# A change to a kernel

A Trainium2 kernel in raw Bass. Each change is traced through the code before it is run; then its result is given, and at the end why.

## The inputs

From the reference program:

~~~python
D_MODEL = 1024
BATCH = 1
SEQ = 512
DEPTH = 1
CTX_LEN = 256
GRID_W = 64
F_GROUPS = 4
F_GROUP_DIM = 128
F_DIM = F_GROUPS * F_GROUP_DIM
NQK_HEADS = 4
NV_HEADS = 8
DK = 128
DV = 128
QK_DIM = NQK_HEADS * DK
V_DIM = NV_HEADS * DV
QKV_DIM = 2 * QK_DIM + V_DIM
CONV_K = 3
CHUNK = 64
BETA_OFF = QKV_DIM
A_OFF = BETA_OFF + 2 * NV_HEADS
GDN_IN_COLS = A_OFF + 2 * NV_HEADS
Z_OFF = GDN_IN_COLS
F_OFF = Z_OFF + V_DIM
GA_OFF = F_OFF + F_DIM
GB_OFF = GA_OFF + D_MODEL
IN_COLS = GB_OFF + D_MODEL
N_EXPERTS = 32
TOP_K = 4
D_EXPERT = D_MODEL
SWIGLU_ALPHA = 1.702
SWIGLU_LIMIT = 7.0
MOE_BLOCK = 128
EPS = 1e-6
DEPTH_2 = 2
HEAD_DIM = 64
NA_HEADS = 4
SW_HEADS = 6
SW_KV_HEADS = 2
AX_HEADS = 6
AX_KV_HEADS = 2
MIX_WIDTH = (NA_HEADS + SW_HEADS + AX_HEADS) * HEAD_DIM
NA_WIN_ROWS = 8
NA_WIN_COLS = 16
SW_RADIUS = 128
BLOCK = 128
T5_BUCKETS = 32
T5_MAX_DIST = 128
ROPE_THETA = 10000.0
FFN_HIDDEN = ((8 * D_MODEL + 3 * 256 - 1) // (3 * 256)) * 256
IN_WIDTH = sum(IN_SPLITS)
def setup_inputs(seed=0):
    out = dict(first_inputs(seed))
    for name, value in second_inputs(seed + 1).items():
        if name != "x":
            out[name + "_2"] = value
    return out
def setup_inputs(seed=0):
    import zlib
    import numpy as np
    out = dict(_drawn_inputs(seed))
    spreads = {}
    factors = {'ctx': 8.0,
     'c_ctx': 8.0,
     'norm1_g': 3.558,
     'gdn_norm_g': 5.773,
     'b_router': 5.091,
     'b_gate': 8.0,
     'b_up': 8.0,
     'b_down': 8.0,
     'g_attn_2': 8.0,
     'rpb_na_2': 7.161,
     'sink_sw_2': 8.0,
     't5_table_2': 8.0,
     'gq_ax_2': 8.0,
     'gk_ax_2': 8.0,
     'g_group_2': 8.0,
     'g_ffn_2': 8.0,
     'g_final_2': 5.451}
    for name, (base, spread) in spreads.items():
        noise = np.random.default_rng([zlib.crc32(name.encode()), seed]).standard_normal(out[name].shape)
        drawn = base * np.exp(spread * noise) if base else spread * noise
        out[name] = __import__('jax').numpy.asarray(drawn.astype(out[name].dtype))
    for name, factor in factors.items():
        out[name] = (out[name] * factor).astype(out[name].dtype)
    return out
~~~

## The kernel

This version passes the check below. Parts that the changes do not touch are left out, as marked.

~~~python
from contextlib import ExitStack
import numpy as np
import concourse.bass as bass
from concourse import mybir
F32 = mybir.dt.float32
F32R = mybir.dt.float32r
I32 = mybir.dt.int32
U32 = mybir.dt.uint32
ACT = mybir.ActivationFunctionType
ALU = mybir.AluOpType
AX = mybir.AxisListType
P = 128
D = 1024
KD = D // P
SEQ = 512
NT = SEQ // P
# ... lines 17 to 19 left out
ROWS = SEQ // GRID_W
EPS = 1e-6
BANK = 512
NQK, NV, DH = 4, 8, 128
QKV = (2 * NQK + NV) * DH
# ... lines 25 to 30 left out
NE, TOPK = 32, 4
# ... lines 32 to 34 left out
LO_ROW = 32
LAYERS = 2
HD = 64
NA_H, SW_H, AX_H, KV_H = 4, 6, 6, 2
# ... lines 39 to 46 left out
        self.hi, self.lo = hi, lo
# ... lines 48 to 52 left out
    nc.tensor.matmul(out, lhs.hi, rhs.hi, start=start, stop=False)
    nc.tensor.matmul(out, lhs.hi, rhs.lo, start=False, stop=False)
    return nc.tensor.matmul(out, lhs.lo, rhs.hi, start=False, stop=stop)
# ... lines 56 to 59 left out
        self.nc, self.name, self.sems, self.rings, self.pool_dma = nc, name, sems, rings, pool_dma
# ... lines 61 to 76 left out
    def sb(self, name, shape, dtype=F32):
        return self.stack.enter_context(self.nc.sbuf_tensor(f"{self.name}_{name}", shape, dtype))
# ... lines 79 to 90 left out
def mod_stage(nc, g, I, C):
    R, RAW, RP = 2, 5, 3
# ... lines 93 to 95 left out
    with Stage(nc, "m1", ["small", "silu", "shi", "slo", "fold", "cols", "colsa", "colsb", "free", "done", "hi", "lo", "zero", "x"], [("w", RAW)], [("norms", 1)]) as st:
# ... lines 97 to 103 left out
        WP = pair(st.sb, "WP", [P, RP, HK, BANK])
        wv = w_mod.rearrange("(p k) n -> p k n", k=KD)
        blk = st.block()
        def column(v):
            return v.rearrange("(p k) -> p k", k=KD)
# ... lines 109 to 176 left out
                    nc.vector.tensor_tensor(WP.lo[:, i % RP], W[:, i % RAW], WP.hi[:, i % RP].bitcast(F32), ALU.subtract).then_inc(s["lo"], 1)
# ... lines 178 to 271 left out
        self.before = [sum(steps[:i]) for i in range(len(steps) + 1)]
# ... lines 273 to 293 left out
            nc.vector.tensor_scalar(acc, piece, scalar, None, ALU.mult).then_inc(s["done"], 1)
        else:
            dve.wait_ge(s["done"], n - stream.pre)
            nc.vector.scalar_tensor_tensor(out=acc, in0=piece, scalar=scalar, in1=acc, op0=ALU.mult, op1=ALU.add).then_inc(s["done"], 1)
# ... lines 298 to 339 left out
def norm_stage(nc, g, name, src, tiles, gain, shift, dst, rows_out=None, begin=None, load=None, known=False, ahead=None, then=None):
    T = tiles * P
    F = 4
    split = isinstance(dst, Pair)
    with Stage(nc, name, ["sq", "rt", "rs", "xn", "tr", "full", "hia", "hid", "lo", "st", "ah"]) as st:
# ... lines 345 to 348 left out
        rs = st.sb("rs", [P, tiles])
        xn = st.sb("xn", [P, tiles, D])
        full = st.sb("full", [P, F, SEQ])
# ... lines 352 to 357 left out
        def _(act):
            def high(k):
                act.wait_ge(s["full"], k + 1)
                nc.scalar.copy(dst.hi[:, k, :], full[:, k % F, 0:T]).then_inc(s["hia"], 1)
# ... lines 362 to 380 left out
                nc.vector.reciprocal(rs[:, :], rt[:, 0:tiles]).then_inc(s["rs"], tiles)
# ... lines 382 to 386 left out
                nc.vector.tensor_scalar(xn[:, t, :], src[:, t, :], rs[:, t:t + 1], None, ALU.mult).then_inc(s["xn"], 1)
# ... lines 388 to 391 left out
                        nc.vector.tensor_copy(dst.hi[:, k, :], full[:, k % F, 0:T]).then_inc(s["hid"], 1)
# ... lines 393 to 395 left out
                    nc.vector.tensor_tensor(dst.lo[:, k, :], full[:, k % F, 0:T], dst.hi[:, k, :].bitcast(F32), ALU.subtract).then_inc(s["lo"], 1)
# ... lines 397 to 419 left out
                sp.wait_ge(s["st"], 16 * tiles)
class TileRoots:
# ... lines 422 to 426 left out
        self.rs = st.sb("nrs", [P, NT])
        self.bias = st.sb("nsb", [P, NT])
# ... lines 429 to 436 left out
    def root(self, act, t):
        nc, g, s = self.nc, self.g, self.s
        if t == 0:
            act.wait_ge(s["nsq"], NT)
        nc.scalar.activation(self.junk, g.x[:, t, BANK:D], ACT.Square, accum_out=g.ss[:, t:t + 1]).then_inc(s["nsr"], 1)
        act.wait_ge(s["nsr"], t + 1)
        act.wait_ge(s["nsb"], 1)
        nc.scalar.activation(g.root[:, t:t + 1], g.ss[:, t:t + 1], ACT.Sqrt, bias=self.bias[:, t:t + 1], scale=1.0 / D).then_inc(s["nrt"], 1)
    def reciprocal(self, dve, t):
        dve.wait_ge(self.s["nrt"], t + 1)
        self.nc.vector.reciprocal(self.rs[:, t:t + 1], self.g.root[:, t:t + 1]).then_inc(self.s["nrs"], 1)
        dve.wait_ge(self.s["nrs"], t + 1)
# ... lines 449 to 452 left out
class TileNorm(TileRoots):
# ... lines 454 to 457 left out
        self.gain, self.shift, self.dst, self.banks = gain, shift, dst, banks
        self.xn = lent[:, 0:2 * D].rearrange("p (b n) -> p b n", n=D)
        self.full = lent[:, 2 * D:4 * D].rearrange("p (b k n) -> p b k n", b=2, n=P)
    def column(self, t, k):
        return self.g.PS[:, self.banks[t][k // self.HALF], (k % self.HALF) * P:(k % self.HALF + 1) * P]
    def low(self, t):
        return slice(None), slice(0, self.HALF), slice(t * P, (t + 1) * P)
    def high(self, t):
        return slice(None), slice(self.HALF, KD), slice(t * P, (t + 1) * P)
    def turn(self, pe, t):
        pe.wait_ge(self.s["nxn"], t + 1)
        if t >= 2:
            pe.wait_ge(self.s["nfa"], t - 1)
            pe.wait_ge(self.s["nfd"], t - 1)
        for n in range(KD):
            k = n // 2 + self.HALF * (n % 2)
            last = self.nc.tensor.transpose(self.column(t, k), self.xn[:, t % 2, k::KD], self.g.ident[:, :])
        last.then_inc(self.s["ntr"], 1)
    def scaled(self, dve, t):
        self.reciprocal(dve, t)
        if t >= 2:
            dve.wait_ge(self.s["ntr"], t - 1)
        self.nc.vector.tensor_scalar(self.xn[:, t % 2, :], self.g.x[:, t, :], self.rs[:, t:t + 1], None, ALU.mult).then_inc(self.s["nxn"], 1)
    def columns_act(self, act, t):
        nc, s, full = self.nc, self.s, self.full[:, t % 2]
# ... lines 483 to 492 left out
    def columns_dve(self, dve, t):
        nc, s, full = self.nc, self.s, self.full[:, t % 2]
# ... lines 495 to 500 left out
    def lows(self, dve, t):
        nc, s, full = self.nc, self.s, self.full[:, t % 2]
# ... lines 503 to 522 left out
class TileOut(TileRoots):
# ... lines 524 to 528 left out
    def turn(self, pe, t):
        pass
# ... lines 531 to 563 left out
def linear_stage(nc, g, name, lhs, kc, tiles, nchunks, who, evac, stream, following=None, extra=None, after=None, residual=None, side=None,
# ... lines 565 to 570 left out
    with Stage(nc, name, ["piece", "mm", "hi", "done", "act", "dve", "ex", "after", "t", "sq", "ah"] + (mods.sems if mods else []) + side.sems + (norm.sems if norm else [])) as st:
        s = st.s
        own, pre = int(first is not None), stream.pre
        WP = pair(st.sb, "WP", [P, RP - own, 2, BANK])
# ... lines 575 to 719 left out
                    nc.vector.tensor_tensor(w.lo, like(ring.slot(n, stream.sources[n]), w.hi), w.hi.bitcast(F32), ALU.subtract).then_inc(s["done"], 1)
# ... lines 721 to 764 left out
        self.nc, self.g, self.oT, self.gain = nc, g, oT, gain
# ... lines 766 to 791 left out
        self.nc, self.g, self.y, self.dst, self.end = nc, g, y, dst, pieces
# ... lines 793 to 819 left out
def qkv_stage(nc, g, I, uT, uTc, qkvT, scratch, W, taps):
    NM, R, RP, SL = QKV // P, 2, 3, 3
# ... lines 822 to 829 left out
    with Stage(nc, "qkv", ["hi", "lo", "small", "tw", "cw", "zero", "mm", "pad", "tap", "con", "silu",
# ... lines 831 to 833 left out
        WP = pair(st.sb, "WP", [P, RP, KD, P])
# ... lines 835 to 868 left out
        def scaled(n):
            return qkvT[:, n // 2, (n % 2) * HALF:(n % 2 + 1) * HALF]
# ... lines 871 to 1053 left out
        def _(dve):
# ... lines 1055 to 1058 left out
            def scale(n):
# ... lines 1060 to 1139 left out
def scan_stage(nc, g, qkvT, oacc, uT, kept, sums, ybuf):
# ... lines 1141 to 1145 left out
    with Stage(nc, "sc", ["ld", "ldq", "abs", "e", "er", "kk", "kq", "L", "A1", "A2", "qd", "bv", "p0", "xm", "x0", "lm",
# ... lines 1147 to 1277 left out
        def _(pe):
# ... lines 1279 to 1290 left out
            def turn(n, b):
                pe.wait_ge(s["L"], 16 * n + (16 if b else 8))
                if n > 1 and b >= 2:
                    pe.wait_ge(s["S"], 16 * (n - 2) + 4 * b + 4)
                if n and want(n - 1) and b >= 2:
                    pe.wait_ge(s["A2"], 4 * (n - 1 - NC) + 2 * (b - 1))
                for j in range(4):
                    last = nc.tensor.transpose(PS4[:, 2 * b + 1, j, :], L(n)[:, b, j, :], g.ident[:, :])
                last.then_inc(s["p0"], 1)
# ... lines 1300 to 1485 left out
def by_token_stage(nc, g, qkvT, uT, kept, sums):
    with Stage(nc, "bt", ["tr", "act", "dve"]) as st:
# ... lines 1488 to 1491 left out
        def place(n):
            c, q = groups[n]
            return g.ktok[:, c] if q == 0 else qkvT[:, NQK + 4 * q:NQK + 4 * q + 4, c * P:(c + 1) * P]
# ... lines 1495 to 1522 left out
def fourier_stage(nc, g, w_in, dft_feat, dft_seq, uT, FT, following, o, rows):
    with Stage(nc, "fft", ["cs", "cl", "rows", "hi", "lo", "mm", "half", "sg", "zero", "fold", "g", "ga", "o", "oh", "sq", "ss", "rt", "rc"], [("w", NG)]) as st:
        s = st.s
        W = st.sb("W", [P, NG, KD, P])
        WP = pair(st.sb, "WP", [P, NG, KD, P])
# ... lines 1528 to 1591 left out
        def _(act):
# ... lines 1593 to 1598 left out
            def high(gr):
                act.wait_ge(s["o"], gr + 1)
                nc.scalar.copy(FT.hi[:, gr, :].rearrange("p (m e) -> p e m", e=2), g.PS[:, gr, :].rearrange("p (e m) -> p e m", e=2)).then_inc(s["oh"], 1)
# ... lines 1602 to 1624 left out
        def _(dve):
# ... lines 1626 to 1636 left out
            def low(gr):
                dve.wait_ge(s["oh"], gr + 1)
                nc.vector.tensor_tensor(FT.lo[:, gr, :].rearrange("p (m e) -> p e m", e=2), g.PS[:, gr, :].rearrange("p (e m) -> p e m", e=2),
                                        FT.hi[:, gr, :].rearrange("p (m e) -> p e m", e=2).bitcast(F32), ALU.subtract)
            for gr in range(NG):
                dve.wait_ge(s["hi"], gr + 1)
                nc.vector.tensor_tensor(WP.lo[:, gr], W[:, gr], WP.hi[:, gr].bitcast(F32), ALU.subtract).then_inc(s["lo"], 1)
# ... lines 1644 to 1660 left out
def first_half(nc, g, I, C, scratch):
    def into(stack):
        return lambda name, shape, dtype=F32: stack.enter_context(nc.sbuf_tensor(name, shape, dtype))
# ... lines 1664 to 1673 left out
    with ExitStack() as big:
# ... lines 1675 to 1700 left out
            g.S = sb("S", [P, 2 * NV, DH])
# ... lines 1702 to 1724 left out
        with ExitStack() as m4:
            gb = into(m4)("gb", [P, NT, D])
            oT = pair(into(m4), "oT", [P, NV, SEQ])
            with ExitStack() as m5:
                ga = into(m5)("ga", [P, 2, BANK])
                def gate_out(e, c, t, bank):
                    dst = ga[:, t % 2, :] if c < 4 else gb[:, t, (c % 2) * BANK:(c % 2 + 1) * BANK]
# ... lines 1732 to 1746 left out
def shape_tables():
    i = np.arange(P)
    ident = np.eye(P, dtype=np.float32)
# ... lines 1750 to 1767 left out
    scale = 1.0 / np.sqrt(SEQ * P)
# ... lines 1769 to 1776 left out
    def sb(name, shape, dtype=F32):
        return ctx.enter_context(nc.sbuf_tensor(name, shape, dtype))
    g = Shared()
    g.PS = ctx.enter_context(nc.psum_tensor("PS", [P, 8, BANK], F32))
# ... lines 1781 to 1786 left out
    g.ident = sb("ident", [P, P])
# ... lines 1788 to 1791 left out
    g.gain = sb("gain", [P, 2, 2, KD])
# ... lines 1793 to 1795 left out
    g.root = sb("root", [P, NT])
# ... lines 1797 to 1805 left out
        m.modcol, m.gain, m.gate = (modcol2, gain2, g.gates[:, 2:4, :]) if i == 1 else (g.modcol, g.gain, g.gates[:, 0:2, :])
# ... lines 1807 to 1820 left out
def router_stage(nc, g, I, r, xrows, gain, shift):
    NS = NT * TOPK
    with Stage(nc, "rt", ["ldw", "ldc", "rs", "xn", "st", "tr", "ha", "hd", "mm", "lgT", "lt", "lg", "v8", "i8", "idf", "nv", "ex", "rc", "oh", "mask",
                          "pos", "nb", "sc", "dst", "pr", "sl", "slu", "int", "pf", "ob", "obt", "op", "tab", "cmp", "eid", "tre"]) as st:
        s = st.s
        rs = st.sb("rs", [P, NT])
        xn = st.sb("xn", [P, NT, D])
# ... lines 1828 to 1871 left out
        def _(pe):
# ... lines 1873 to 1896 left out
            nc.tensor.matmul(g.PS[0:1, 4, 0:P], eid[:, :], g.ident[:, :], start=True, stop=True).then_inc(s["tre"], 1)
            for t in range(NT):
                pe.wait_ge(s["obt"], t + 1)
                pe.wait_ge(s["op"], t + 1)
                for k in range(TOPK):
                    last = nc.tensor.matmul(g.PS[:, 3, 0:NBLK], op[:, t, k, :], ob[:, t, k, :], start=t == 0 and k == 0, stop=t == NT - 1 and k == TOPK - 1)
            last.then_inc(s["tab"], 1)
        @blk.scalar
        def _(act):
            for k in range(0, KD, 2):
                act.wait_ge(s["tr"], k + 1)
                nc.scalar.activation(h2T[:, k, :], g.PS[:, k, :], ACT.Identity, scale=gain[:, k:k + 1], bias=shift[:, k:k + 1]).then_inc(s["ha"], 1)
            act.wait_ge(s["mm"], 1)
            act.wait_ge(s["ldc"], 16 * 5)
            nc.scalar.activation(lgT[:, :], g.PS[0:NE, 0, :], ACT.Identity, bias=br[:, 0:1]).then_inc(s["lgT"], 1)
            act.wait_ge(s["nv"], 1)
            for t in range(NT):
                nc.scalar.activation(ex[:, t, :], v8[:, t, 0:TOPK], ACT.Exp, bias=nv[:, t:t + 1], accum_out=sm[:, t:t + 1]).then_inc(s["ex"], 1)
        @blk.vector
        def _(dve):
            nc.vector.reciprocal(rs[:, :], g.root[:, :]).then_inc(s["rs"], 1)
            dve.wait_ge(s["rs"], 1)
            for t in range(NT):
                nc.vector.tensor_scalar(xn[:, t, :], g.x[:, t, :], rs[:, t:t + 1], None, ALU.mult).then_inc(s["xn"], 1)
            for k in range(1, KD, 2):
                dve.wait_ge(s["tr"], k + 1)
                nc.vector.tensor_scalar(h2T[:, k, :], g.PS[:, k, :], gain[:, k:k + 1], shift[:, k:k + 1], ALU.mult, ALU.add).then_inc(s["hd"], 1)
# ... lines 1924 to 1937 left out
            for t in range(NT):
                nc.vector.tensor_tensor(oh[:, t], iota[:, None, 0:NE].to_broadcast([P, TOPK, NE]),
                                        idf[:, t, 0:TOPK, None].to_broadcast([P, TOPK, NE]), ALU.is_equal).then_inc(s["oh"], 1)
# ... lines 1941 to 1943 left out
            nc.vector.reciprocal(rc[:, :], sm[:, :]).then_inc(s["rc"], 1)
            dve.wait_ge(s["rc"], 1)
            nc.vector.tensor_tensor(r.wk[:, :, :], ex[:, :, :], rc[:, :, None].to_broadcast([P, NT, TOPK]), ALU.mult)
# ... lines 1947 to 1949 left out
            for b in range(1, SEQ // P):
                dve.wait_ge(s["nb"], b)
                nc.vector.scalar_tensor_tensor(out=nb[:, :], in0=cnt, scalar=float(b * P), in1=nb[:, :], op0=ALU.is_gt, op1=ALU.add).then_inc(s["nb"], 1)
            dve.wait_ge(s["nb"], SEQ // P)
            nc.vector.tensor_tensor_scan(end[:, :], g.ones[:, 0:NE], nb[:, :], 0.0, ALU.mult, ALU.add).then_inc(s["sc"], 1)
            dve.wait_ge(s["sc"], 1)
            nc.vector.tensor_tensor(base[:, :], end[:, :], nb[:, :], ALU.subtract).then_inc(s["sc"], 1)
            nc.vector.tensor_scalar(cmp[:, :], end[:, :], iotap[:, 0:1], None, ALU.is_le).then_inc(s["cmp"], 1)
            dve.wait_ge(s["sc"], 2)
            for t in range(NT):
                nc.vector.scalar_tensor_tensor(out=dest[:, t, :], in0=base[:, :], scalar=float(P), in1=g.PS[:, 2, t * NE:(t + 1) * NE],
                                               op0=ALU.mult, op1=ALU.add).then_inc(s["dst"], 1)
            dve.wait_ge(s["cmp"], 1)
            nc.vector.reduce_sum(eid[:, :], cmp[:, :], AX.X).then_inc(s["eid"], 1)
            for t in range(NT):
                dve.wait_ge(s["dst"], t + 1)
                nc.vector.tensor_tensor(pr[:, t], oh[:, t], dest[:, t, None, :].to_broadcast([P, TOPK, NE]), ALU.mult).then_inc(s["pr"], 1)
# ... lines 1967 to 1976 left out
            for t in range(NT):
                nc.vector.tensor_tensor(ob[:, t], iota[:, None, 0:NBLK].to_broadcast([P, TOPK, NBLK]),
                                        pbf[:, 1, t, :, None].to_broadcast([P, TOPK, NBLK]), ALU.is_equal).then_inc(s["ob"], 1)
            for t in range(NT):
                dve.wait_ge(s["ob"], t + 1)
                nc.vector.tensor_scalar(ob[:, t], ob[:, t], tokf[:, t:t + 1], None, ALU.mult).then_inc(s["obt"], 1)
                nc.vector.tensor_tensor(op[:, t], iota[:, None, :].to_broadcast([P, TOPK, P]),
                                        pbf[:, 0, t, :, None].to_broadcast([P, TOPK, P]), ALU.is_equal).then_inc(s["op"], 1)
            nc.vector.tensor_copy(r.meta[0:1, P:P + 1], end[0:1, NE - 1:NE])
            nc.vector.tensor_scalar(r.meta[0:1, P + 1:P + 2], end[0:1, NE - 1:NE], -1.0, None, ALU.add)
# ... lines 1987 to 1990 left out
def experts_stage(nc, g, I, r, xrows, ybuf, gain, shift):
    RAW, RP, STEP = 6, 4, 12
    with Stage(nc, "ex", ["tx", "xf", "xh", "xT", "gm", "um", "sg", "h", "act", "ta", "ah", "aT", "y", "yst", "icp", "step",
# ... lines 1994 to 1996 left out
        WP = pair(st.sb, "WP", [P, RP, 2, D])
# ... lines 1998 to 2014 left out
        tr = g.PS[:, 0:2, :].rearrange("p b (k n) -> p (b k) n", n=P)
        def last_block(eng):
            return eng.value_load(r.meta[0:1, P + 1:P + 2], min_val=SEQ * TOPK // P - 1, max_val=MAXBLK - 1)
# ... lines 2018 to 2020 left out
        def _(sp):
# ... lines 2022 to 2027 left out
            def bias(row, b, e):
                for first in (0, LO_ROW):
                    sp.dma_start(brow[first + row:first + row + 1, :], b[bass.ds(e, 1), :]).then_inc(s["brow"], 16)
            last = last_block(sp)
            e0 = expert(0)
            for c in range(8):
                piece(0, c, (wg, wu)[c % 2], e0, c // 2)
                if c == 1:
                    sp.wait_ge(s["bz"], 1)
                    for row, b in enumerate((bg, bu)):
                        bias(row, b, e0)
            with sp.Fori(0, last) as j:
                ej = expert(j)
                en = expert(j + 1)
                for c in range(8, 16):
                    piece(j, c, (wg, wu)[c % 2], en, (c - 8) // 2)
                    if c == 9:
                        sp.wait_ge(s["bl"], j + 1)
                        bias(0, bg, en)
                        bias(1, bu, en)
# ... lines 2048 to 2069 left out
        def _(pe):
            last = last_block(pe)
            def trans_x():
                for k in range(KD):
                    done = nc.tensor.transpose(tr[:, k, :], xg[:, k::KD], g.ident[:, :])
                done.then_inc(s["tx"], 1)
            def trans_a():
                for k in range(KD):
                    done = nc.tensor.transpose(tr[:, k, :], ga[:, k::KD], g.ident[:, :])
                done.then_inc(s["ta"], 1)
            def product(j, c, rows, half, bank):
                pe.wait_ge(*split(j, c))
                for q in range(2):
                    k = 2 * half + q
                    for h in range(2):
                        done = matmul3(nc, g.PS[:, bank + h, :], rows[:, k, :], WP[:, c % RP, q, h * BANK:(h + 1) * BANK],
                                       k == 0, k == KD - 1)
                done.then_inc(s["used"], 1)
            def biases():
                for row in range(2):
                    for h in range(2):
                        nc.tensor.matmul(g.PS[:, 2 + 2 * row + h, :], sel[:, row, :], bp[:, h * BANK:(h + 1) * BANK], start=False, stop=False)
# ... lines 2092 to 2129 left out
        def _(act):
            last = last_block(act)
            def hi(j, c):
# ... lines 2133 to 2135 left out
                nc.scalar.copy(WP.hi[:, c % RP], W[:, c % RAW]).then_inc(s["hi"], 1)
            def bias_hi(n):
                act.wait_ge(s["brow"], n * 64)
                nc.scalar.copy(bp[0:LO_ROW + 2, :], brow[:, :]).then_inc(s["bh"], 1)
            def x_out(n, to):
                act.wait_ge(s["tx"], n)
                for k in range(KD):
                    done = nc.scalar.activation(xf[:, k, :], tr[:, k, :], ACT.Identity, scale=gain[:, k:k + 1], bias=shift[:, k:k + 1])
                done.then_inc(s["xf"], 1)
                act.wait_ge(s["xf"], n)
                nc.scalar.copy(to.hi[:, :, :], xf[:, :, :]).then_inc(s["xh"], 1)
            def a_out(n):
                act.wait_ge(s["ta"], n)
                for h in range(2):
                    done = nc.scalar.copy(aT.hi[:, h * 4:(h + 1) * 4, :], tr[:, h * 4:(h + 1) * 4, :])
                done.then_inc(s["ah"], 1)
            def sigmoid(n):
                act.wait_ge(s["gm"], n)
                nc.scalar.activation(sg[:, :], ga[:, :], ACT.Sigmoid, scale=ALPHA).then_inc(s["sg"], 1)
            def result(j, used):
                act.wait_ge(s["used"], used)
                act.wait_ge(s["yst"], j * 16 + 16)
                for h in range(2):
                    done = nc.scalar.copy(yb[:, h * BANK:(h + 1) * BANK], down[:, h, :])
                done.then_inc(s["y"], 1)
# ... lines 2161 to 2197 left out
        def _(dve):
            last = last_block(dve)
            def lo(j, c):
                dve.wait_ge(s["hi"], j * STEP + (c + 1))
                nc.vector.tensor_tensor(WP.lo[:, c % RP], W[:, c % RAW], WP.hi[:, c % RP].bitcast(F32), ALU.subtract).then_inc(s["lo"][c % RP], 1)
            def bias_lo(n):
                dve.wait_ge(s["bh"], n)
                low = slice(LO_ROW, LO_ROW + 2)
                nc.vector.tensor_tensor(bp[low, :], brow[low, :], bp[low, :].bitcast(F32), ALU.subtract).then_inc(s["bl"], 1)
            def x_lo(n, to):
                dve.wait_ge(s["xh"], n)
                nc.vector.tensor_tensor(to.lo[:, :, :], xf[:, :, :], to.hi[:, :, :].bitcast(F32), ALU.subtract).then_inc(s["xT"], 1)
            def a_lo(n):
                dve.wait_ge(s["ah"], n)
                nc.vector.tensor_tensor(aT.lo[:, :, :], tr, aT.hi[:, :, :].bitcast(F32), ALU.subtract).then_inc(s["aT"], 1)
# ... lines 2213 to 2216 left out
            def activate(n):
                dve.wait_ge(s["um"], n)
                dve.wait_ge(s["gm"], n)
                nc.vector.scalar_tensor_tensor(out=ub[:, :], in0=ub[:, :], scalar=1.0, in1=ga[:, :], op0=ALU.add, op1=ALU.mult).then_inc(s["h"], 1)
# ... lines 2221 to 2225 left out
            for row in range(2):
                done = nc.vector.tensor_tensor(sel[:, row, :], g.ident[:, row:row + 1].to_broadcast([P, P]),
                                               g.ident[:, LO_ROW + row:LO_ROW + row + 1].to_broadcast([P, P]), ALU.add)
            done.then_inc(s["sel"], 1)
            lo(0, 0)
            x_lo(1, aT)
            for c in range(1, 4):
                lo(0, c)
            bias_lo(1)
            for c in range(4, 7):
                lo(0, c)
            x_lo(2, xT)
            for c in range(7, 11):
                lo(0, c)
            clamp(8)
            activate(1)
            with dve.Fori(0, last) as j:
                lo(j, 11)
                lo(j, 12)
                bias_lo(j + 2)
                lo(j, 13)
                lo(j, 14)
                lo(j, 15)
                a_lo(j + 1)
                lo(j, 16)
                lo(j, 17)
                lo(j, 18)
                clamp(j * STEP + 16)
                lo(j, 19)
                activate(j + 2)
                lo(j, 20)
                x_lo(j + 3, xT)
                lo(j, 21)
                lo(j, 22)
# ... lines 2260 to 2268 stand in the diff
        gr = st.sb("gr", [P, D])
        wp = st.sb("wp", [P, NT, TOPK, NE])
        wf = st.sb("wf", [P, NT, NE])
        wft = st.sb("wft", [NE, SEQ])
        dg = st.sb("dg", [P, NT, PK, P])
        acc = st.sb("acc", [P, 2, D])
        junk = st.sb("junk", [P, D])
        ss = st.sb("ss", [P, 2, NT])
# ... lines 2277 to 2289 stand in the diff
            sp.dma_start(gr[:, :], I["final_norm_g"].rearrange("(o n) -> o n", o=1).to_broadcast([P, D])).then_inc(s["ldg"], 16)
            sp.wait_ge(s["y"][(N - 5) % R], 16 * ((N - 5) // R + 1))
            begin.begin(sp, g.ring)
        @blk.gpsimd
        def _(pool):
            for n, (t, k) in enumerate(items):
                if n >= R and k < PK:
                    pool.wait_ge(s["acc"], PK * (t - R // TOPK) + k + 1)
                if n >= R and k >= PK:
                    pool.wait_ge(s["row"], PK * (t - R // TOPK) + k - PK + 1)
                nc.gpsimd.indirect_dma_start(yg[:, n % R, :], None, ybuf,
                                             bass.IndirectOffsetOnAxis(ap=r.slot[:, t, k:k + 1], axis=0)).then_inc(s["y"][n % R], 16)
# ... lines 2302 to 2309 stand in the diff
            last.then_inc(s["wt"], 1)
            pe.wait_ge(s["wft"], 1)
            pe.wait_ge(s["ldb"], 16)
            for t in range(NT):
                if t >= 2:
                    pe.wait_ge(s["row"], PK * (t - 2) + 1)
                for h in range(2):
                    nc.tensor.matmul(sums(t)[:, h, :], wft[:, t * P:(t + 1) * P], bd[:, h * BANK:(h + 1) * BANK], start=True, stop=False)
                for k in range(PK):
                    n = t * TOPK + k
                    pe.wait_ge(s["dg"], t * PK + k + 1)
                    pe.wait_ge(s["y"][n % R], 16 * (n // R + 1))
# ... lines 2322 to 2341 stand in the diff
            def root(q, t):
# ... lines 2343 to 2367 stand in the diff
            dve.wait_ge(s["wp"], 1)
            nc.vector.reduce_sum(wf[:, :, :], wp[:, :, :, :].rearrange("p t k e -> p t e k"), AX.X).then_inc(s["wf"], 1)
            for t in range(NT):
# ... lines 2371 to 2377 stand in the diff
                    dve.wait_ge(s["y"][n % R], 16 * (n // R + 1))
                    if k > PK:
                        dve.wait_ge(s["row"], PK * t + k - PK)
                    before = acc[:, t % 2, :] if k > PK else sums(t).rearrange("p h n -> p (h n)")
                    nc.vector.scalar_tensor_tensor(out=acc[:, t % 2, :], in0=yg[:, n % R, :], scalar=r.wk[:, t, k:k + 1], in1=before,
                                                   op0=ALU.mult, op1=ALU.add).then_inc(s["row"], 1)
                dve.wait_ge(s["row"], PK * (t + 1))
# ... lines 2385 to 2404 stand in the diff
    r = Shared()
    r.wk = sb("r_wk", [P, NT, TOPK])
    r.slot = sb("r_slot", [P, NT, TOPK], U32)
    r.oh = sb("r_oh", [P, NT, TOPK, NE])
    r.idx = sb("r_idx", [P, NBLK], U32)
    r.idc = sb("r_idc", [P, 1], U32)
    r.meta = sb("r_meta", [1, P + 2], I32)
    gain, shift = g.gain[:, 1, 0, :], g.modcol[:, 3 * KD:4 * KD, 0]
    router_stage(nc, g, I, r, scratch.xrows, gain, shift)
    experts_stage(nc, g, I, r, scratch.xrows, scratch.ybuf, gain, shift)
    return r
SW_OFF = 3 * NA_H * HD
AX_OFF = SW_OFF + (SW_H + 2 * KV_H) * HD
SCALE = HD ** -0.5
RB = 512
NA_WIN_R, NA_WIN_C = 8, 16
NDR = 2 * NA_WIN_R - 2
class AxialNorm(Side):
    sems = ["xsq", "xss", "xrt", "xrc", "xn", "xgn", "xr", "xo"]
    FIRST = 10
    NH = AX_H + KV_H
    def __init__(self, nc, g, pj, vv):
        self.nc, self.g, self.vv = nc, g, vv
        self.x = pj[:, :, AX_OFF:AX_OFF + self.NH * HD].rearrange("p t (h d) -> p t h d", d=HD)
    def tiles(self, st):
        NH = self.NH
        self.s = st.s
        self.sq = st.sb("xsq", [P, 2, NH, HD])
        self.ss = st.sb("xss", [P, NT, NH])
        self.rt = st.sb("xrt", [P, NT, NH])
        self.rc = st.sb("xrc", [P, NT, NH])
        self.gg = st.sb("xgg", [P, 2, HD])
        self.cs = st.sb("xcs", [P, NT, 2, 2, HD // 4])
        self.tmp = st.sb("xtmp", [P, 4, NH, 2, HD // 4])
# ... lines 2439 to 2441 left out
    def act(self, act, p):
# ... lines 2443 to 2450 left out
        if p == self.FIRST + 1:
            act.wait_ge(s["xss"], NT)
            nc.scalar.activation(self.rt[:, :, :], self.ss[:, :, :], ACT.Sqrt, bias=self.g.eps[:, 0:1], scale=1.0 / HD).then_inc(s["xrt"], 1)
    def dve(self, dve, p):
# ... lines 2455 to 2459 left out
        if p == self.FIRST + 1:
            dve.wait_ge(s["xrt"], 1)
            nc.vector.reciprocal(self.rc[:, :, :], self.rt[:, :, :]).then_inc(s["xrc"], 1)
# ... lines 2463 to 2465 left out
    def tile(self, dve, t):
        nc, s, x, tmp, gg, NH = self.nc, self.s, self.x, self.tmp, self.gg, self.NH
        nc.vector.tensor_tensor(x[:, t], x[:, t], self.rc[:, t, :, None].to_broadcast([P, NH, HD]), ALU.mult).then_inc(s["xn"], 1)
        dve.wait_ge(s["xn"], t + 1)
# ... lines 2470 to 2485 left out
        nc.vector.tensor_tensor(x1, tmp[:, 0], tmp[:, 1], ALU.subtract).then_inc(s["xo"], 1)
        nc.vector.tensor_tensor(x2, tmp[:, 2], tmp[:, 3], ALU.add).then_inc(s["xo"], 1)
# ... lines 2488 to 2495 left out
HEADS = NA_H + SW_H + AX_H
# ... lines 2497 to 2522 left out
def attention_stage(nc, g, name, pj, qs, ks, vv, landed, mk, sk, small, gg, hT, following, first):
    N = HEADS * NT
    SLOT, AT = SEQ + 4, 4
# ... lines 2526 to 2559 left out
    with Stage(nc, name, ["two", "ct", "ch", "cl", "vh", "vl", "neg", "mk", "mp", "ah",
                          "sk", "zf", "sc", "bs", "ex", "rd", "na", "tr", "ph", "pl", "hd", "pv", "y", "ss", "rt", "rs", "fu", "hh"]) as st:
# ... lines 2562 to 2566 left out
        sc, rs = room.sc, room.rs
# ... lines 2568 to 2573 left out
        def columns(j):
            return room.ycol[:, j, :]
# ... lines 2576 to 2583 left out
        def _(pool):
# ... lines 2585 to 2589 left out
            for n in (2, 3):
                at, src = vparts[n]
                pool.wait_ge(s["vh"], n + 1)
                nc.gpsimd.tensor_tensor(at(vv.lo), src, at(vv.hi).bitcast(F32), ALU.subtract).then_inc(s["vl"], 1)
            pool.wait_ge(g.tables, landed)
            for h in range(1, NA_H):
                nc.gpsimd.tensor_tensor(g.natab[:, h], g.natab[:, h], mk[:, None, :].to_broadcast([P, NDR, GRID_W]), ALU.add).then_inc(s["mp"], 1)
            for n in range(LAST):
                if n < N and is_sw(n):
# ... lines 2599 to 2601 left out
                if 0 < n <= N:
                    pool.wait_ge(s["rd"], n)
                    nc.gpsimd.tensor_scalar(score(n - 1), score(n - 1), rd[:, n - 1:n], None, ALU.mult).then_inc(s["na"], 1)
                for a in range(2):
                    if n == (NA_H + 1) * NT + 2 * a:
                        pool.wait_ge(s["hd"], 2 * NA_H - 1 + a)
                        at = (slice(None), a, 2 - a, slice(a * P, (a + 1) * P))
# ... lines 2609 to 2611 left out
            first.split(pool, g.ring, following, 0, s["ah"])
        @blk.tensor
        def _(pe):
            for c, (kind, i) in enumerate(cols):
# ... lines 2616 to 2618 left out
                for t in range(NT):
                    last = nc.tensor.transpose(g.PS[:, c % 8, t * P:(t + 1) * P], twice[:, c % DUP, t].rearrange("p b d -> p (b d)"), g.ident[:, :])
                last.then_inc(s["ct"], 1)
            for n in range(-1, LAST):
                m = n + 1
                if m < N:
# ... lines 2625 to 2634 left out
                if 0 <= m < N:
# ... lines 2636 to 2639 left out
                    for k in range(k1 - k0):
                        last = nc.tensor.transpose(g.PS[:, 3 + m % 2, k * P:(k + 1) * P], sc[:, m % 4, AT + k * P:AT + (k + 1) * P], g.ident[:, :])
                    last.then_inc(s["tr"], 1)
# ... lines 2643 to 2670 left out
        def _(act):
            for c, (kind, i) in enumerate(cols):
                act.wait_ge(s["ct"], c + 1)
                if kind == "k":
                    nc.scalar.copy(ks.hi[:, i, :], g.PS[:, c % 8, :]).then_inc(s["ch"], 1)
                else:
                    nc.scalar.mul(qs[:, i, :], g.PS[:, c % 8, :], SCALE).then_inc(s["ch"], 1)
                if c == 7:
                    for at, src in vparts:
                        nc.scalar.copy(at(vv.hi), src).then_inc(s["vh"], 1)
            for n in range(LAST):
                m = n - 4
                if 0 <= m < N:
                    hh, t = divmod(m, NT)
                    k0, k1 = keys(m)
                    act.wait_ge(s["tr"], m + 1)
# ... lines 2687 to 2689 left out
                    nc.scalar.copy(pT.hi[:, t // 2, k0:k1, (t % 2) * P:(t % 2 + 1) * P], view).then_inc(s["ph"], 1)
                if n < N:
# ... lines 2692 to 2696 left out
                    nc.scalar.activation(at, at, ACT.Exp, scale=-1.0, bias=mn[:, n:n + 1], accum_out=den[:, n:n + 1]).then_inc(s["ex"], 1)
                j, at = divmod(n - 14, 8)
                if at == 0 and 0 <= j < PAIRS:
# ... lines 2700 to 2702 left out
                    nc.scalar.mul(columns(j), g.PS[:, 5 + j % 2, :], gg[:, j:j + 1]).then_inc(s["y"], 1)
                    nc.scalar.activation(squares(j), g.PS[:, 5 + j % 2, :], ACT.Square).then_inc(s["y"], 1)
                q = group_step(n, 1)
                if q is not None:
# ... lines 2707 to 2709 left out
                    nc.scalar.activation(rs, g.PS[:, 7, :], ACT.Sqrt, bias=g.eps[:, 0:1], scale=1.0 / GROUPS[q][2]).then_inc(s["rt"], 1)
                k = column_step(n, 4)
                if k is not None:
                    act.wait_ge(s["fu"], k + 1)
                    nc.scalar.copy(hT.hi[:, k, :], columns(k)).then_inc(s["hh"], 1)
        @blk.vector
        def _(dve):
            nc.vector.tensor_scalar(nk[:, :], sk[:, :], -1.0, None, ALU.mult).then_inc(s["neg"], 1)
            nc.vector.memset(zero[:, :], 0.0).then_inc(s["neg"], 1)
            for c, (kind, i) in enumerate(cols):
                dve.wait_ge(s["ch"], c + 1)
                if kind == "k":
                    nc.vector.tensor_tensor(ks.lo[:, i, :], g.PS[:, c % 8, :], ks.hi[:, i, :].bitcast(F32), ALU.subtract).then_inc(s["cl"], 1)
                else:
                    low = qs[HD:P, i, :]
                    nc.vector.scalar_tensor_tensor(out=low, in0=g.PS[HD:P, c % 8, :], scalar=SCALE, in1=low.bitcast(F32),
                                                   op0=ALU.mult, op1=ALU.subtract).then_inc(s["cl"], 1)
            for n in (0, 1):
                at, src = vparts[n]
                dve.wait_ge(s["vh"], n + 1)
                nc.vector.tensor_tensor(at(vv.lo), src, at(vv.hi).bitcast(F32), ALU.subtract)
            dve.wait_ge(g.tables, landed)
            nc.vector.tensor_tensor(g.natab[:, 0], g.natab[:, 0], mk[:, None, :].to_broadcast([P, NDR, GRID_W]), ALU.add).then_inc(s["mk"], 1)
            dve.wait_ge(s["neg"], 2)
            dve.wait_ge(s["mk"], 1)
            for n in range(LAST):
                if n < N:
# ... lines 2737 to 2739 left out
                    if hh < NA_H:
                        i0 = NA_WIN_R - 2 - 2 * t
                        bias = g.natab[:, hh, i0:i0 + ROWS, :].rearrange("p i c -> p (i c)")
# ... lines 2743 to 2745 left out
                    elif is_sw(n):
                        o = (k0 - (t - 1)) * P
                        bias = g.swtab[:, hh - NA_H, o:o + w]
                        start = nk[:, hh - NA_H:hh - NA_H + 1]
                    else:
                        bias = zero[:, 0:1].to_broadcast([P, w])
# ... lines 2752 to 2755 left out
                    if n >= 4:
                        dve.wait_ge(s["tr"], n - 3)
                    nc.vector.tensor_tensor_reduce(out=score(n), in0=g.PS[:, n % 3, 0:w], in1=bias, scale=-1.0, scalar=start,
                                                   op0=ALU.add, op1=ALU.min, accum_out=mn[:, n:n + 1]).then_inc(s["bs"], 1)
                m = n - 1
                if 0 <= m < N:
                    dve.wait_ge(s["ex"], m + 1)
                    nc.vector.reciprocal(rd[:, m:m + 1], den[:, m:m + 1]).then_inc(s["rd"], 1)
                m = n - 4
                if 0 <= m < N:
# ... lines 2766 to 2784 left out
class LateGroup(Side):
# ... lines 2786 to 2791 left out
    def room(pj):
        N, SLOT = HEADS * NT, SEQ + 4
# ... lines 2794 to 2799 left out
        r.rs = flat[:, 4 * SLOT + (PAIRS + 2) * SEQ:behind]
# ... lines 2801 to 2833 left out
def ffn_up_stage(nc, g, name, hT, ha, stream, following, acc, first):
    RP = 3
    mods, ring = stream.mods, g.ring
    NB = 3 if mods else 4
    with Stage(nc, name, ["hi", "done", "gu", "sl", "ha", "hh", "hl"] + (mods.sems if mods else [])) as st:
        s = st.s
        pre, slot0 = stream.pre, first.view(stream.sources[0])
        WP = pair(st.sb, "WP", [P, RP - 1, KD, P])
# ... lines 2842 to 2892 left out
                            nc.vector.tensor_tensor(w.lo, ring.slot(n, stream.sources[n]), w.hi.bitcast(F32), ALU.subtract).then_inc(s["done"], 1)
# ... lines 2894 to 2906 left out
def layer_streams(nc, g, I, l):
    following = g.mods[2 + l] if l + 1 < LAYERS else None
    def columns(w, n):
        return [w[:, :, c * BANK:(c + 1) * BANK] for c in range(n // BANK)]
    st = Shared()
    rest = ModUnits(nc, g, [(g.mods[1], u) for u in (3, 4, 5)]) if l == 0 else None
    wi = columns(I["w_in_2"][l].rearrange("(p k) n -> p k n", k=KD), IN2)
    st.pj = Stream(linear_pieces([wi[c] for c in PJ_ORDER], KD), rest, evenly(3 * KD, 13))
    st.wo = Stream(linear_pieces(columns(I["w_o_2"][l].rearrange("(k p) n -> p k n", p=P), D), KD))
    st.fu = Stream(ffn_up_pieces(I["w_gu_2"][l]), ModUnits(nc, g, [(following, u) for u in range(6)]) if following else None, one_by_one)
    st.fd = Stream(linear_pieces(columns(I["w_down_2"][l].rearrange("(m p) n -> p m n", p=P), D), MF))
    return st
def layer(nc, g, I, l, scratch, streams, r, right, firsts, hT, out, first):
# ... lines 2920 to 2922 left out
    g.modcol, g.gain, g.gate = m.modcol, m.gain, m.gate
# ... lines 2924 to 2929 left out
    with ExitStack() as ctx:
        def sb(name, shape, stack=ctx):
            return stack.enter_context(nc.sbuf_tensor(named(name), shape, F32))
# ... lines 2933 to 2936 left out
        with ExitStack() as att:
# ... lines 2938 to 2967 left out
            with nc.sbuf_tensor(named("lqs"), [P, HEADS, SEQ], F32R) as qs:
# ... lines 2969 to 3061 left out
    I = {k[3:]: nc.dram_tensor(k, v.shape, _mybir.dt.from_np(v.dtype), kind="ExternalInput").ap() for k, v in arrays.items()}
# ... lines 3063 to 3066 left out
~~~

## The check

Each version is built for the chip and then run in the instruction-level simulator with its race detector on. The run must end, and the outputs must be finite and agree with the reference within bounds. A version can fail by a data race, a semaphore race, a deadlock, NaN or inf, wrong values, a read of memory that it has not written, or a refusal by the build. The simulator fills memory that was never written with NaN and refuses most reads of bytes that still belong to an earlier tile.

## Change 1, to the kernel above

~~~diff
--- before.py
+++ after.py
@@ -2260,9 +2260,9 @@
             a_lo(last + 1)
             lo(last, 11)
 def combine_stage(nc, g, I, r, ybuf, gate, gain, shift, dst, begin, ahead):
-    R, F, N, PK = 8, 4, NT * TOPK, TOPK // 2
+    R, N, PK, KA = 8, NT * TOPK, TOPK // 2, KD // 2
     with Stage(nc, "cb", ["row", "ldb", "ldg", "wp", "wf", "wt", "wft", "dg", "acc", "sum", "m", "done", "sq1", "rt1", "rs1", "fin", "sq2", "rt2", "rs2",
-                          "xn", "tr", "full", "hia", "hid", "lo", "ah"], pool_dma=[("y", R)]) as st:
+                          "xn", "tr", "fa", "fd", "hi", "lo", "ah"], pool_dma=[("y", R)]) as st:
         s = st.s
         yg = st.sb("yg", [P, R, D])
         bd = st.sb("bd", [NE, D])
@@ -2277,13 +2277,15 @@
         rt = st.sb("rt", [P, 2, NT])
         rs = st.sb("rs", [P, 2, NT])
         xn = st.sb("xn", [P, NT, D])
-        full = st.sb("full", [P, F, SEQ])
+        full = st.sb("full", [P, 2, KD, P])
         blk = st.block()
         items = [(t, k) for t in range(NT) for k in range(TOPK)]
         def sums(t):
             return g.PS[:, 2 * (t % 2):2 * (t % 2) + 2, :]
-        def column(k):
-            return g.PS[:, (4 + k) % 8, :]
+        def column(t, k):
+            return g.PS[:, 4 + 2 * (t % 2) + k // 4, (k % 4) * P:(k % 4 + 1) * P]
+        def place(t):
+            return slice(None), slice(None), slice(t * P, (t + 1) * P)
         @blk.sync
         def _(sp):
             sp.dma_start(bd[:, :], I["b_down"][0]).then_inc(s["ldb"], 16)
@@ -2302,8 +2304,6 @@
             ahead.split(pool, g.ring, begin, 0, s["ah"])
         @blk.tensor
         def _(pe):
-            def turn(t, k):
-                return nc.tensor.transpose(column(k)[:, t * P:(t + 1) * P], xn[:, t, k::KD], g.ident[:, :])
             pe.wait_ge(s["wf"], 1)
             for t in range(NT):
                 last = nc.tensor.transpose(g.PS[0:NE, 7, t * P:(t + 1) * P], wf[:, t, :], g.ident[:, :])
@@ -2322,20 +2322,13 @@
                     for h in range(2):
                         last = nc.tensor.matmul(sums(t)[:, h, :], dg[:, t, k, :], yg[:, n % R, h * BANK:(h + 1) * BANK], start=False, stop=k == PK - 1)
                     last.then_inc(s["acc"], 1)
+            for t in range(NT):
+                pe.wait_ge(s["xn"], t + 1)
                 if t >= 2:
-                    pe.wait_ge(s["xn"], t - 1)
-                    for k in range(4):
-                        turn(t - 2, k)
-            for t in range(2, NT):
-                pe.wait_ge(s["xn"], t + 1)
-                for k in range(4):
-                    last = turn(t, k)
-                    if t == NT - 1:
-                        last.then_inc(s["tr"], 1)
-            pe.wait_ge(s["row"], PK * (NT - 1) + 1)
-            for k in range(4, KD):
-                for t in range(NT):
-                    last = turn(t, k)
+                    pe.wait_ge(s["fa"], t - 1)
+                    pe.wait_ge(s["fd"], t - 1)
+                for k in range(KD):
+                    last = nc.tensor.transpose(column(t, k), xn[:, t, k::KD], g.ident[:, :])
                 last.then_inc(s["tr"], 1)
         @blk.scalar
         def _(act):
@@ -2343,25 +2336,45 @@
                 nc.scalar.activation(junk[:, :], g.x[:, t, :], ACT.Square, accum_out=ss[:, q, t:t + 1]).then_inc(s[("sq1", "sq2")[q]], 1)
                 act.wait_ge(s[("sq1", "sq2")[q]], t + 1)
                 nc.scalar.activation(rt[:, q, t:t + 1], ss[:, q, t:t + 1], ACT.Sqrt, bias=g.eps[:, 0:1], scale=1.0 / D).then_inc(s[("rt1", "rt2")[q]], 1)
-            def high(k):
-                act.wait_ge(s["full"], k + 1)
-                nc.scalar.copy(dst.hi[:, k, :], full[:, k % F, :]).then_inc(s["hia"], 1)
+            def first_root(t):
+                act.wait_ge(s["done"], t + 1)
+                root(0, t)
+            def second_root(t):
+                act.wait_ge(s["fin"], t + 1)
+                root(1, t)
+            def scaled(t):
+                act.wait_ge(s["rs2"], t + 1)
+                nc.scalar.mul(xn[:, t, :], g.x[:, t, :], rs[:, 1, t:t + 1]).then_inc(s["xn"], 1)
+            def columns(t):
+                act.wait_ge(s["tr"], t + 1)
+                if t >= 2:
+                    act.wait_ge(s["lo"], t - 1)
+                for k in range(KA):
+                    last = nc.scalar.activation(full[:, t % 2, k, :], column(t, k), ACT.Identity, scale=gain[:, k:k + 1], bias=shift[:, k:k + 1])
+                last.then_inc(s["fa"], 1)
+            def high(t):
+                act.wait_ge(s["fa"], t + 1)
+                act.wait_ge(s["fd"], t + 1)
+                nc.scalar.copy(dst.hi[place(t)], full[:, t % 2]).then_inc(s["hi"], 1)
             act.wait_ge(s["wt"], 1)
             nc.scalar.copy(wft[:, :], g.PS[0:NE, 7, :]).then_inc(s["wft"], 1)
-            for t in range(NT):
-                act.wait_ge(s["done"], t + 1)
-                root(0, t)
-                act.wait_ge(s["fin"], t + 1)
-                root(1, t)
-                act.wait_ge(s["rs2"], t + 1)
-                nc.scalar.mul(xn[:, t, :], g.x[:, t, :], rs[:, 1, t:t + 1]).then_inc(s["xn"], 1)
-            for k in range(KD):
-                act.wait_ge(s["tr"], k + 1)
-                if k >= F:
-                    act.wait_ge(s["lo"], k - F + 1)
-                nc.scalar.activation(full[:, k % F, :], column(k), ACT.Identity, scale=gain[:, k:k + 1], bias=shift[:, k:k + 1]).then_inc(s["full"], 1)
-                if k % 2:
-                    high(k - 1)
+            first_root(0)
+            first_root(1)
+            second_root(0)
+            first_root(2)
+            scaled(0)
+            second_root(1)
+            columns(0)
+            first_root(3)
+            scaled(1)
+            second_root(2)
+            second_root(3)
+            scaled(2)
+            high(0)
+            scaled(3)
+            for t in range(1, NT):
+                columns(t)
+                high(t)
         @blk.vector
         def _(dve):
             nc.vector.tensor_tensor(wp[:, :, :, :], r.oh[:, :, :, :], r.wk[:, :, :, None].to_broadcast([P, NT, TOPK, NE]), ALU.mult).then_inc(s["wp"], 1)
@@ -2371,7 +2384,7 @@
                 for k in range(PK):
                     nc.vector.tensor_scalar(dg[:, t, k, :], g.ident[:, :], r.wk[:, t, k:k + 1], None, ALU.mult).then_inc(s["dg"], 1)
             dve.wait_ge(s["ldg"], 16)
-            for t in range(NT):
+            def gathered(t):
                 dve.wait_ge(s["acc"], PK * (t + 1))
                 for k in range(PK, TOPK):
                     n = t * TOPK + k
@@ -2385,20 +2398,44 @@
                 nc.vector.tensor_tensor(acc[:, t % 2, :], acc[:, t % 2, :], gate[:, 1, :], ALU.mult).then_inc(s["m"], 1)
                 dve.wait_ge(s["m"], t + 1)
                 nc.vector.tensor_tensor(g.x[:, t, :], g.x[:, t, :], acc[:, t % 2, :], ALU.add).then_inc(s["done"], 1)
+            def final_norm(t):
                 dve.wait_ge(s["rt1"], t + 1)
                 nc.vector.reciprocal(rs[:, 0, t:t + 1], rt[:, 0, t:t + 1]).then_inc(s["rs1"], 1)
                 dve.wait_ge(s["rs1"], t + 1)
                 nc.vector.scalar_tensor_tensor(out=g.x[:, t, :], in0=g.x[:, t, :], scalar=rs[:, 0, t:t + 1], in1=gr[:, :], op0=ALU.mult, op1=ALU.mult).then_inc(s["fin"], 1)
+            def reciprocal(t):
                 dve.wait_ge(s["rt2"], t + 1)
                 nc.vector.reciprocal(rs[:, 1, t:t + 1], rt[:, 1, t:t + 1]).then_inc(s["rs2"], 1)
-            for k in range(KD):
-                if k % 2:
-                    dve.wait_ge(s["full"], k + 1)
-                    nc.vector.tensor_copy(dst.hi[:, k, :], full[:, k % F, :]).then_inc(s["hid"], 1)
-                    dve.wait_ge(s["hid"], k // 2 + 1)
-                else:
-                    dve.wait_ge(s["hia"], k // 2 + 1)
-                nc.vector.tensor_tensor(dst.lo[:, k, :], full[:, k % F, :], dst.hi[:, k, :].bitcast(F32), ALU.subtract).then_inc(s["lo"], 1)
+            def columns(t):
+                dve.wait_ge(s["tr"], t + 1)
+                if t >= 2:
+                    dve.wait_ge(s["lo"], t - 1)
+                for k in range(KA, KD):
+                    last = nc.vector.tensor_scalar(full[:, t % 2, k, :], column(t, k), gain[:, k:k + 1], shift[:, k:k + 1], ALU.mult, ALU.add)
+                last.then_inc(s["fd"], 1)
+            def low(t):
+                dve.wait_ge(s["hi"], t + 1)
+                nc.vector.tensor_tensor(dst.lo[place(t)], full[:, t % 2], dst.hi[place(t)].bitcast(F32), ALU.subtract).then_inc(s["lo"], 1)
+            gathered(0)
+            gathered(1)
+            final_norm(0)
+            gathered(2)
+            reciprocal(0)
+            final_norm(1)
+            gathered(3)
+            reciprocal(1)
+            final_norm(2)
+            final_norm(3)
+            columns(0)
+            reciprocal(2)
+            reciprocal(3)
+            columns(1)
+            low(0)
+            low(1)
+            columns(2)
+            low(2)
+            columns(3)
+            low(3)
 def moe(nc, g, I, scratch, right):
     def sb(name, shape, dtype=F32):
         return right.enter_context(nc.sbuf_tensor(name, shape, dtype, side="right"))
~~~

### Trace

1. The diff, hunk by hunk. Constants: NT=4, TOPK=4, PK=2, KD=8, KA=4, R=8.
- Hunk 1: drops F, adds KA; semaphores full, hia, hid give way to fa, fd, hi.
- Hunk 2: `full` becomes [P, 2, KD, P]; `column(t, k)` is bank 4+2(t%2)+k//4, 128 columns at (k%4)*P; `place(t)` is new.
- Hunks 3 and 4: PE transposes move to a loop after all sums, 8 per tile, one `tr` per tile, waits on xn, fa, fd. The wait `row >= PK*(NT-1)+1` is removed.
- Hunk 5: ACT order is rearranged; `columns(t)` reads k=0..3, `high(t)` copies a whole `full` half.
- Hunks 6 and 7: DVE is split into gathered, final_norm, reciprocal, columns (k=4..7) and low.

2. Shapes and banks. `full` shrinks from 4*512 to 2*8*128 floats, which is 2048 both ways, so it does not change size: 8 KiB. For even t, ACT reads bank 4 and DVE bank 5; for odd t, banks 6 and 7. The largest bank is 4+2+1=7. `dst.hi[place(t)]` is [P, KD, 128], matching `full[:, t % 2]`. The DVE `tensor_scalar` has one PSUM tensor input and two float32 pointer scalars; `low` reads SBUF only. Every operand is legal for its engine.

3. Does the removed `row` wait leave a hazard? It guarded the old transposes into banks 0..3, which `sums(t)` uses. The new transposes use only banks 4..7, so it guards nothing now. Bank 7 also holds the `wf` transposes, read by the `wft` copy; PE executes `pe.wait_ge(s["wft"], 1)` before any sum and so before `column(1, 4)`.

4. Can the engines wait in a cycle? PE sums: tile 0 and 1 need dg and gathers n=0,1,4,5. Tile 2 needs row>=1 and gathers 8,9, which need acc>=1,2. Tile 3 needs row>=3 and gathers 12,13 (acc>=3,4); pool reaches 12 after gathers 10,11 (row>=1,2), given by gathered(0). row 3 comes from gathered(1). The sums depend on nothing from ACT beyond wft.
- DVE gathered(0), gathered(1): done=2. ACT first_root(0), (1): rt1=2.
- final_norm(0): fin=1; second_root(0): rt2=1. gathered(2) (acc>=6, gathers 10,11): done=3; first_root(2).
- reciprocal(0): rs2=1; scaled(0): xn=1. final_norm(1): fin=2; second_root(1): rt2=2.
- ACT columns(0) needs tr>=1: PE has finished tile 3 sums (row>=3 met), xn=1, so tr=1; fa=1.
- gathered(3) needs acc>=8 and gathers 14,15 (row>=3,4): done=4; first_root(3): rt1=4.
- reciprocal(1): rs2=2; final_norm(2), (3): fin=4; DVE columns(0): fd=1. scaled(1): xn=2; second roots: rt2=4.
- reciprocal(2), (3): rs2=4; scaled(2); high(0): hi=1; scaled(3): xn=4.
- PE tile 1: tr=2. DVE columns(1): fd=2, low(0): lo=1. ACT columns(1), high(1): hi=2; low(1): lo=2.
- PE tile 2 needs fa, fd>=1; tile 3 needs >=2. columns(2) needs lo>=1, columns(3) lo>=2. All are met, and the stage runs to low(3).

5. PSUM and `full` reuse. PE tile t>=2 overwrites the banks of t-2 after `fa >= t-1` and `fd >= t-1`, each attached to the last read of its engine. Readers wait for `tr >= t+1`, attached to the eighth transpose; the Trainium skill, "PSUM — Partial Sum Buffer", states that matmuls start and complete in program order. `full[:, t % 2]` is rewritten after `lo >= t-1`; low(t-2) waited for hi, so high(t-2) has finished reading too. `high(t)` waits on both fa and fd. Each semaphore here has a single incrementing engine, so no wait can be met by a foreign increment. These accesses close.

6. `acc[:, t % 2]` on DVE. Previously the waits on rt1 and rs1 of tile t lay between tiles. Question: is the first write of gathered(t), `out=acc[:, t % 2, :]` at k=2 with `before = sums(t)`, ordered after the read of the same half by the add of tile t-2 (`.then_inc(s["done"], 1)`)?
- t=2: gathered(2) follows final_norm(0), which waits `rt1 >= 1`; that root followed `done >= 1`. Tile 0's add has completed.
- t=3: between lie final_norm(1), waiting `rt1 >= 2`, which followed `done >= 2`. Closed by that chain.

7. `g.x`. final_norm(t) rewrites `g.x[:, t]` after rt1>=t+1, which implies done and sq1 for t. second_root waits on fin; scaled(t) waits on rs2, which follows rt2 and fin. Slices `ss`, `rt`, `rs` are separate per (q, t). All ordered.

8. `junk` on ACT. Each root's Square writes all of `junk`, then `act.wait_ge(sq, t + 1)` holds ACT until it completes. The next root's Square is issued after that wait, so first_root(0) then first_root(1), and second_root(2) then second_root(3), are ordered write after write. The counts rise in t order for each of sq1 and sq2.

9. Same-engine neighbours. ACT columns(t) then high(t): `fa >= t+1` covers the read after write. DVE low(t) reads `full` k=4..7 written by DVE columns(t): hi>=t+1 implies fd>=t+1. DVE columns(2) overwrites `full[:, 0]` directly after low(1), with `lo >= 1` covering low(0); columns(3) follows low(2) with `lo >= 2`. final_norm(2) and (3) touch separate tiles.

10. Bank collisions across tiles. While PE writes banks 6,7 for tile 1, DVE may read 5: a different bank. PE's tile 0 transposes into 4,5 can overlap DVE reading sums(3) in banks 2,3. PE writes alternate nowhere into a bank under read, given step 5. No bank is shared between two engines at once.

11. Values. The old layout gave `dst[:, k, t*P + j]` = transpose of `xn[:, t, k::KD]` times gain[k] plus shift[k]. The new one writes `full[:, t%2, k, j]` with the same formula and copies it to `dst.hi[:, k, t*P + j]`. All hi values now come from the ACT copy, half of which did before; lo is the remainder against the stored hi. All k and t are covered. Earlier use of banks 4..7 and later use of `dst` lie across stage boundaries, whose code is left out.

12. Weighing. No deadlock, unordered access or changed value came out of the printed lines. The riskiest new access is the rewrite of `acc[:, 1]` in gathered(3) against tile 1's add, closed by `dve.wait_ge(s["rt1"], t + 1)` in final_norm(1); next is the reuse of banks 4 and 5, closed by the fa and fd waits on PE. The version is expected to pass.

Verdict before the run: it passes the check (chance of passing: 88 in 100).

### Result

The version passed the check. It also gave the right result on a Trainium2 chip.

## Why change 1 passed

A near version failed with a data race:

~~~text
PsumBankConflict: PSUM bank conflict (core 0): Activation READ(PS) and the earlier DVE READ(PS) both use PSUM bank 6, partitions 0-31, and nothing orders them: the earlier instruction is DVE instruction #1914 and engine Activation is only synchronized with DVE instructions through #1912.
[cut]
~~~

From that version to this one:

~~~diff
--- before.py
+++ after.py
@@ -2261,5 +2261,5 @@
             lo(last, 11)
 def combine_stage(nc, g, I, r, ybuf, gate, gain, shift, dst, begin, ahead):
-    R, N, PK, KA = 8, NT * TOPK, TOPK // 2, 2
+    R, N, PK, KA = 8, NT * TOPK, TOPK // 2, KD // 2
     with Stage(nc, "cb", ["row", "ldb", "ldg", "wp", "wf", "wt", "wft", "dg", "acc", "sum", "m", "done", "sq1", "rt1", "rs1", "fin", "sq2", "rt2", "rs2",
                           "xn", "tr", "fa", "fd", "hi", "lo", "ah"], pool_dma=[("y", R)]) as st:
~~~

The weakest place is the split of the PSUM reads between ACT and DVE. Both `columns(t)` wait on `tr >= t + 1` and, from tile 2 on, on `lo >= t - 1`; neither wait orders ACT's `range(KA)` reads of a tile against DVE's `range(KA, KD)` reads of the same tile. The bank comes from `4 + 2 * (t % 2) + k // 4`. With `KA = KD // 2` = 4 the split falls on the bank edge: ACT reads k=0..3 in bank 4 or 6, DVE reads k=4..7 in bank 5 or 7.

With `KA` = 2, DVE also reads k=2 and 3, in ACT's bank, at other columns. The rule comes from the Trainium skill, "PSUM — Partial Sum Buffer": two engines on one bank and quadrant collide, read against read and disjoint columns included. The message agrees: an Activation read and a DVE read both use bank 6, partitions 0-31.

Bank 6 means odd t. The pair is likely ACT and DVE `columns(1)`; ACT's preceding `scaled(3)` syncs with DVE only through `reciprocal(3)`. Tile 0 is likely not named because DVE `columns(0)` comes after `final_norm(3)`, which waits on `first_root(3)`, issued after ACT's `columns(0)`. The near version on a chip: not run. The skill page reports status 1004 and wrong reads for such overlaps.

The trace in hindsight. Steps 2 and 10 decided it: "ACT reads bank 4 and DVE bank 5", 6 and 7 for odd t. Step 12 named the `acc[:, 1]` rewrite as the riskiest access and did not rank the unordered ACT and DVE reads, where the near version broke; no step said that, from tile 1 on, only `KA` matching `k // 4` keeps them apart. Step 11 rested on left-out stage boundaries for banks 4..7 and `dst`, and its claim that all k and t land correctly assumed the unprinted shape of `dst`. The chip run gave right values there; the simulator found no race.

To carry over. When two engines share the evacuation of one PSUM tile in the same quadrants with no wait between them, compute the bank of every index each engine reads, and check that the split constant lands on the bank boundary; disjoint columns of one bank and quadrant still collide.
